# A change to a kernel

A Trainium2 kernel in Tile. Each change is traced through the code before it is run; then its result is given, and at the end why.

## The inputs

From the reference program:

~~~python
D_MODEL = 1024
BATCH = 1
SEQ = 256
DEPTH = 1
DEC_BATCH = 1
DEC_SEQ = 512
PAST_LEN = 128
PLE_DIM = 256
N_ATTN_HEADS = 8
ATTN_HEAD_DIM = 64
ATTN_WIDTH = N_ATTN_HEADS * ATTN_HEAD_DIM
DILATED_PATTERNS = ((128, 1), (512, 4), (2048, 16))
REL_BUCKETS = 32
REL_MAX_DISTANCE = 1024
SSD_HEADS = 8
SSD_HEAD_DIM = 64
SSD_INNER = SSD_HEADS * SSD_HEAD_DIM
SSD_GROUPS = 2
SSD_STATE = 128
SSD_CONV = 5
SSD_CHUNK = 128
CONV_DIM = SSD_INNER + 2 * SSD_GROUPS * SSD_STATE
MIX_WIDTH = ATTN_WIDTH + SSD_INNER
IN_PROJ = 3 * ATTN_WIDTH + SSD_INNER + CONV_DIM + 2 * SSD_HEADS
PROJ_SPLITS = (ATTN_WIDTH, 2 * ATTN_WIDTH, 3 * ATTN_WIDTH, 3 * ATTN_WIDTH + SSD_INNER, 3 * ATTN_WIDTH + SSD_INNER + CONV_DIM)
N_EXPERTS = 16
EXPERT_FF = 2816
CAPACITY_FACTOR = 2
EPS = 1e-6
kernel_name = 'hybrid_dilated_ssd_expert_choice_encoder'
_drawn_inputs = setup_inputs
def setup_inputs(seed: int = 0) -> dict:
    key = jax.random.key(seed)
    ks = jax.random.split(key, 24)
    f32 = jnp.float32
    nrm = lambda k, shape, scale: jax.random.normal(k, shape, f32) * scale
    gain = lambda k, shape: 1.0 + 0.05 * jax.random.normal(k, shape, f32)
    dt0 = jnp.exp(jax.random.uniform(ks[10], (DEPTH, 2, SSD_HEADS), f32, math.log(1e-3), math.log(1e-1)))
    return {
        'x_prompt': nrm(ks[0], (BATCH, SEQ, D_MODEL), 1.0),
        'x_sample': nrm(ks[1], (DEC_BATCH, DEC_SEQ, D_MODEL), 1.0),
        'p_prompt': nrm(ks[2], (DEPTH, BATCH, SEQ, PLE_DIM), 1.0),
        'p_sample': nrm(ks[3], (DEPTH, DEC_BATCH, DEC_SEQ, PLE_DIM), 1.0),
        'rel_bias': nrm(ks[4], (REL_BUCKETS, N_ATTN_HEADS), 0.2),
        'g_mix': gain(ks[5], (DEPTH, D_MODEL)),
        'w_in': nrm(ks[6], (DEPTH, D_MODEL, IN_PROJ), D_MODEL ** -0.5),
        'conv_w': nrm(ks[7], (DEPTH, SSD_CONV, CONV_DIM), SSD_CONV ** -0.5),
        'conv_b': nrm(ks[8], (DEPTH, CONV_DIM), 0.02),
        'dt_bias': dt0 + jnp.log(-jnp.expm1(-dt0)),
        'a_log': jnp.log(jax.random.uniform(ks[9], (DEPTH, 2, SSD_HEADS), f32, 1.0, 16.0)),
        'd_skip': gain(ks[11], (DEPTH, SSD_HEADS)),
        'g_ssd': gain(ks[12], (DEPTH, SSD_INNER)),
        'w_out': nrm(ks[13], (DEPTH, MIX_WIDTH, D_MODEL), MIX_WIDTH ** -0.5),
        'g_ffn': gain(ks[14], (DEPTH, D_MODEL)),
        'w_router': nrm(ks[15], (DEPTH, D_MODEL, N_EXPERTS), D_MODEL ** -0.5),
        'w_gate': nrm(ks[16], (DEPTH, N_EXPERTS, D_MODEL, EXPERT_FF), D_MODEL ** -0.5),
        'w_up': nrm(ks[17], (DEPTH, N_EXPERTS, D_MODEL, EXPERT_FF), D_MODEL ** -0.5),
        'w_down': nrm(ks[18], (DEPTH, N_EXPERTS, EXPERT_FF, D_MODEL), EXPERT_FF ** -0.5),
        'g_pg': gain(ks[19], (DEPTH, D_MODEL)),
        'w_pg': nrm(ks[20], (DEPTH, D_MODEL, D_MODEL), D_MODEL ** -0.5),
        'w_ple': nrm(ks[21], (DEPTH, PLE_DIM, D_MODEL), PLE_DIM ** -0.5),
        'g_ple': gain(ks[22], (DEPTH, D_MODEL)),
        'g_final': gain(ks[23], (D_MODEL,)),
    }
def setup_inputs(seed=0):
    import zlib
    import numpy as np
    out = dict(_drawn_inputs(seed))
    spreads = {}
    factors = {'rel_bias': 3.078, 'd_skip': 2.88, 'g_pg': 7.25, 'g_ple': 2.845, 'conv_b': 3.048}
    for name, (base, spread) in spreads.items():
        noise = np.random.default_rng([zlib.crc32(name.encode()), seed]).standard_normal(out[name].shape)
        drawn = base * np.exp(spread * noise) if base else spread * noise
        out[name] = __import__('jax').numpy.asarray(drawn.astype(out[name].dtype))
    for name, factor in factors.items():
        out[name] = (out[name] * factor).astype(out[name].dtype)
    return out
~~~

## The kernel

This version passes the check below. Parts that the changes do not touch are left out, as marked.

~~~python
import math
from contextlib import ExitStack, nullcontext
import numpy as np
import concourse.bass as bass
import concourse.tile as tile
from concourse import mybir
from concourse._compat import with_exitstack
F32 = mybir.dt.float32
BF16 = mybir.dt.bfloat16
F32R = mybir.dt.float32r
I32 = mybir.dt.int32
U32 = mybir.dt.uint32
AF = mybir.ActivationFunctionType
ALU = mybir.AluOpType
AX = mybir.AxisListType
PSUM = bass.MemoryType.PSUM
DRAM = bass.MemoryType.DRAM
P = 128
D = 1024
KD = D // P
NT = 6
T = NT * P
GROUPS = ((2, 4), (0, 2))
H = 8
HD = 64
W = 512
FF = 2816
NE = 16
CAPS = (64, 32)
NB = 3
FR = FF // 2
FC = FR // 4
DC = D // 4
KF = FR // P
PLE = 256
EPS = 1e-6
TD = 511
NEG = -1.0e30
class Group:
    def __init__(self, i):
        self.i = i
        self.t0, self.nt = GROUPS[i]
        self.n = self.nt * P
class Stream:
    def __init__(self, nc, items):
        self.nc, self.items = nc, items
        self.free_raw, self.free_pairs, self.raw, self.hl = [], [], {}, {}
        self.n_dma = self.n_split = self.n_use = 0
        self.retired, self.joining = None, (None, [])
        self.within = nullcontext
    def add(self, pool, n_raw, n_pairs=0):
        self.free_raw += [(pool, f"r{i}") for i in range(n_raw)]
        self.free_pairs += [((pool, f"h{i}"), (pool, f"l{i}")) for i in range(n_pairs)]
        self.pump()
    def join(self, pool):
        self.joining = pool, []
    def retire(self, pool):
        self.free_raw = [s for s in self.free_raw if s[0] is not pool]
        self.retired = pool
    def tile(self, slot, i, dtype):
        k, n = self.items[i][1:]
        t = slot[0].tile([P, 2048], dtype, tag=slot[1], bufs=1, name="ws")
        return t[:, :k * n].rearrange("p (k n) -> p k n", k=k)
    def pump(self):
        while self.free_raw and self.n_dma < len(self.items):
            s = self.free_raw.pop(0)
            t = self.tile(s, self.n_dma, F32)
            self.nc.sync.dma_start(t, self.items[self.n_dma][0])
            self.raw[self.n_dma] = t, s
            self.n_dma += 1
    def split(self):
        i = self.n_split
        if i >= self.n_dma or not self.free_pairs:
            return False
        pair = self.free_pairs.pop(0)
        hi, lo = (self.tile(s, i, F32R) for s in pair)
        raw, s = self.raw.pop(i)
        with self.within():
            self.nc.scalar.activation(hi, raw, AF.Copy)
        self.nc.vector.tensor_tensor(lo, raw, hi, op=ALU.subtract)
        self.hl[i] = (hi, lo), pair
        self.n_split += 1
        if s[0] is self.joining[0]:
            self.joining[1].append(s)
            if len(self.joining[1]) == 2:
                self.free_pairs.append(tuple(self.joining[1]))
                self.joining = None, []
        elif s[0] is not self.retired:
            self.free_raw.append(s)
        self.pump()
        return True
    def ahead(self, n):
        while self.n_split < self.n_use + n and self.split():
            pass
    def get(self):
        while self.n_split <= self.n_use:
            if not self.split():
                raise ValueError("no slot for the next weights")
        self.n_use += 1
        return self.n_use - 1, self.hl[self.n_use - 1][0]
    def free(self, i):
        self.free_pairs.append(self.hl.pop(i)[1])
class Feed:
    SLOT = FR
    def __init__(self, nc, items):
        self.nc, self.items = nc, items
        self.slots, self.held = [], {}
        self.n_dma = self.n_use = 0
    def add(self, pool, n):
        self.slots += [(pool, f"s{i}") for i in range(n)]
        self.pump()
    def tile(self, slot, n, dtype=F32):
        return slot[0].tile([P, self.SLOT], dtype, tag=slot[1], bufs=1, name="wf")[:, :n]
    def pump(self):
        while self.slots and self.n_dma < len(self.items):
            slot = self.slots.pop(0)
            src = self.items[self.n_dma]
            t = self.tile(slot, src.shape[-1])
            self.nc.sync.dma_start(t, src)
            self.held[self.n_dma] = t, slot
            self.n_dma += 1
    def get(self):
        self.n_use += 1
        return self.n_use - 1, self.held[self.n_use - 1][0]
    def free(self, i):
        self.slots.append(self.held.pop(i)[1])
        self.pump()
    def take(self, n, dtype=F32):
        return self.tile(self.slots.pop(0), n, dtype)
@with_exitstack
def block_kernel(ctx, tc, x_prompt, x_sample, p_prompt, p_sample, rel_bias, g_mix, w_in, conv_w, conv_b, dt_bias,
                 a_log, d_skip, g_ssd, w_out, g_ffn, w_router, w_gate, w_up, w_down, g_pg, w_pg, w_ple, g_ple,
                 g_final, c_masks, c_table, c_rows, y_prompt, y_sample):
    nc, E = tc.nc, mybir.EngineType
    S, Q = Group(0), Group(1)
    def rows(prompt, sample, t):
        return prompt[t * P:(t + 1) * P, :] if t < 2 else sample[(t - 2) * P:(t - 1) * P, :]
    x_rows = lambda t: rows(x_prompt[0], x_sample[0], t)
    p_rows = lambda t: rows(p_prompt[0, 0], p_sample[0, 0], t)
    N_B, N_C, N_D, PLE_A = 8, 11, 6, 4
    PAD_L, PAD_R = 88, 24
    y_rows = lambda t: rows(y_prompt[0], y_sample[0], t)
    def row_bcast(v, n):
        return bass.AP(tensor=v.tensor, offset=v.offset, ap=[[0, P], [1, n]])
    def pool(name, side):
        return tc.alloc_tile_pool(name=name, bufs=1, side=side, reuse_waits="tile")
    def cols(w, c0, n):
        return w[:, c0:c0 + n].rearrange("(k p) c -> p k c", p=P), w.shape[0] // P, n
    def halves(w, c0, n):
        k = 2048 // n
        return [cols(w[r:r + k * P, :], c0, n) for r in range(0, w.shape[0], k * P)]
    proj_xbc = [cols(w_in[0], 2048 + 256 * c, 256) for c in range(4)]
    proj_xbc.insert(1, cols(w_in[0], 3072, 16))
    proj_z = [cols(w_in[0], 1536 + 256 * c, 256) for c in range(2)]
    proj_q, proj_k, proj_v = ([cols(w_in[0], 512 * j + 256 * c, 256) for c in range(2)] for j in range(3))
    proj_o = [cols(w_out[0][r:r + 512, :], 512 * c, 512) for r in (512, 0) for c in range(2)]
    items = 2 * (proj_xbc + proj_z + proj_v + proj_q + proj_k) + proj_o
    items.append((w_ple[0].rearrange("(k p) c -> p k c", p=P), 2, D))
    ws = Stream(nc, items)
    def ups(e, r):
        return [w[0, e, P * k:P * (k + 1), FR * r:FR * (r + 1)] for k in range(KD) for w in (w_gate, w_up)]
    def downs(e, r):
        return [w_down[0, e, FR * r + P * k:FR * r + P * (k + 1), :] for k in range(KF)]
    def by_tile(ap):
        return ap.rearrange("p (k j c) -> p j k c", j=4, c=32)
    order = []
    for e in range(NE):
        for r in range(2):
            order += ups(e, r) + (downs(e - 1 + r, 1 - r) if e + r else [])
    order += downs(NE - 1, 1) + [w_pg[0][k * P:(k + 1) * P, :] for k in range(KD)]
    wf = Feed(nc, order)
    cpool = pool("consts", "left")
    w_a = pool("w_a", "left")
    mxa = pool("mxa", "left")
    mxs = pool("mxs", "left")
    dram = ctx.enter_context(tc.tile_pool(name="dram", bufs=1, space=DRAM))
    psum = ctx.enter_context(tc.tile_pool(name="psum", bufs=1, space=PSUM))
    def bank(tag, bufs):
        return psum.tile([P, 512], F32, tag=tag, bufs=bufs, name=tag)
    pA = lambda: bank("pA", 2)
    pB = lambda: bank("pB", 3)
    pT = lambda: bank("pT", 2)
    pO = lambda: bank("pO", 1)
    masks = cpool.tile([P, 6, P], F32, name="masks")
    ident, u_le, u_ge, m_gt, m_lt, ones = (masks[:, i, :] for i in range(6))
    mhalf = cpool.tile([P, 2], F32, name="mhalf")
    rowc = cpool.tile([P, 19], F32, name="rowc")
    feat = cpool.tile([P, 48], F32, name="feat")
    dtb = cpool.tile([P, 2 * H], F32, name="dtb")
    a_neg = cpool.tile([P, 2 * H], F32, name="a_neg")
    dsk = cpool.tile([P, H], F32, name="dsk")
    wr = cpool.tile([P, KD, NE], F32, name="wr")
    gates = cpool.tile([P, NB, NE], F32, name="gates")
    quart = cpool.tile([P, NB, NE], I32, name="quart")
    cpool.tile([P, PAD_L], F32, name="pad_l")
    tbl = dram.tile([H, 1024], F32, name="tbl")
    tbl_rep = dram.tile([H, P, 1024], F32, name="tbl_rep")
    for g in (S, Q):
        g.hn_d, g.acc_d = (dram.tile([4 * g.n, DC], F32, name=f"{x}{g.i}") for x in ("hn_d", "acc_d"))
        g.hn_rows, g.acc_rows = (x.rearrange("(t j) c -> t (j c)", j=4) for x in (g.hn_d, g.acc_d))
    latest, squares, halves_ = [], [], []
    def mm3(out, st, mv, first, last):
        (sh, sl), (mh, ml) = st, mv
        nc.tensor.matmul(out, lhsT=sh, rhs=mh, start=first, stop=False)
        nc.tensor.matmul(out, lhsT=sh, rhs=ml, start=False, stop=False)
        latest[:] = [nc.tensor.matmul(out, lhsT=sl, rhs=mh, start=False, stop=last)]
    def rstd_of(p, ss, n, width):
        r = p.tile([P, n], F32, tag="rstd", bufs=3, name="rstd")
        nc.vector.tensor_scalar(r, ss, 1.0 / width, EPS, op0=ALU.mult, op1=ALU.add)
        nc.gpsimd.tensor_tensor(r, r, mhalf[:, :n], op=ALU.pow)
        return r
    def sumsq(p, src, scr):
        ss = p.tile([P, 1], F32, tag="ss", bufs=3, name="ss")
        squares[:] = [nc.scalar.activation(scr, src, AF.Square, accum_out=ss)]
        return ss
    def transposes(src, k0, k, n=P, bank=None):
        p = (bank or pT)()
        for j in range(k):
            nc.tensor.transpose(p[:, j * n:(j + 1) * n], src[:, (k0 + j) * P:(k0 + j + 1) * P], ident[:n, :n])
        return p[:, :k * n].rearrange("p (j q) -> p j q", j=k)
    def split_to(hi, lo, src):
        halves_[:] = [nc.scalar.activation(hi, src, AF.Copy)]
        nc.vector.tensor_tensor(lo, src, hi, op=ALU.subtract)
    def heads(ap):
        return ap.rearrange("p (h e) -> p h e", e=HD)
    def bc(ap, n):
        return ap.unsqueeze(2).to_broadcast([ap.shape[0], ap.shape[1], n])
    pending, later = [], []
    def flush():
        due = pending + later
        pending.clear()
        later.clear()
        for f in due:
            g = f()
            if g:
                later.append(g)
    def drive(dense, side, per, keep=3):
        due = 0.0
        for unit, evac in dense:
            flush()
            due += per
            while due >= 1.0:
                due -= 1.0
                next(side, None)
            unit()
            pending.append(evac)
            ws.ahead(keep)
    def chain(*gens):
        for gn in gens:
            yield from gn
    def beside(*gens):
        gens = list(gens)
        while gens:
            for gn in gens[:]:
                if next(gn, gens) is gens:
                    gens.remove(gn)
            yield
    def norm(x, gm, scr):
        r = rstd_of(cpool, sumsq(cpool, x, scr), 1, D)
        nc.vector.scalar_tensor_tensor(x, x, r, gm, op0=ALU.mult, op1=ALU.mult)
    def turn_in(g, t, xn, k0, bank=None):
        h_ap, l_ap = g.hT(k0, slice(t * P, (t + 1) * P))
        split_to(h_ap, l_ap, transposes(xn, k0, 4, bank=bank))
    def feat_units(g, m_list, evac):
        st, tok = {}, slice(0, g.n)
        for u, (m, n) in enumerate(m_list):
            res = {}
            def unit(u=u, m=m, n=n, res=res):
                if u == 0:
                    st["i"], st["w"] = ws.get()
                wh, wl = st["w"]
                res["o"] = o = pA()[:n, :g.n]
                for k in range(KD):
                    mm3(o, (wh[:, k, m:m + n], wl[:, k, m:m + n]), g.hk(k, tok), k == 0, k == KD - 1)
                if u == len(m_list) - 1:
                    ws.free(st["i"])
            yield unit, lambda res=res, m=m: evac(m, res["o"])
    def tok_units(g, evac):
        st = {}
        for t in range(g.nt):
            res = {}
            def unit(t=t, res=res):
                if t == 0:
                    st["i"], st["w"] = ws.get()
                wh, wl = st["w"]
                res["o"] = o = pA()[:, :256]
                for k in range(KD):
                    mm3(o, g.hk(k, slice(t * P, (t + 1) * P)), (wh[:, k, :], wl[:, k, :]), k == 0, k == KD - 1)
                if t == g.nt - 1:
                    ws.free(st["i"])
            yield unit, lambda res=res, t=t: evac(t, res["o"])
    two = [(0, P), (P, P)]
    def units_xbc(g, late):
        def conv_evac(m, o, c):
            mt = 2 * c + m // P
            xp = g.xp[mt % 2]
            nc.scalar.activation(xp[:, 2:2 + g.n], o, AF.Copy)
            dst = g.xsT[:, mt, :] if mt < 4 else g.bcT[:, mt - 4, :]
            n = g.n
            nc.scalar.activation(dst, xp[:, 0:n], AF.Identity, scale=feat[:, mt:mt + 1], bias=feat[:, 40 + mt:41 + mt])
            for j in range(1, 5):
                nc.vector.scalar_tensor_tensor(dst, xp[:, j:j + n], feat[:, 8 * j + mt:8 * j + mt + 1], dst,
                                               op0=ALU.mult, op1=ALU.add)
            return None if late else lambda: nc.scalar.activation(dst, dst, AF.Silu) and None
        def dt_evac(m, o):
            raw = g.dtraw
            nc.scalar.activation(raw, o, AF.Copy)
            def rest():
                p = pT()
                for j in range(g.nt):
                    nc.tensor.transpose(p[:, j * 16:(j + 1) * 16], raw[:, j * P:(j + 1) * P], ident[:16, :16])
                nc.vector.tensor_tensor(g.dtr, p[:, :g.nt * 16].rearrange("p (j h) -> p j h", h=16),
                                        dtb.unsqueeze(1).to_broadcast([P, g.nt, 16]), op=ALU.add)
                g.dt_known = True
            return rest
        for b in range(2):
            nc.gpsimd.memset(g.xp[b][:, 0:2], 0.0)
            nc.gpsimd.memset(g.xp[b][:, g.n + 2:g.n + 4], 0.0)
        for c in range(4):
            yield from feat_units(g, two, lambda m, o, c=c: conv_evac(m, o, c))
            if c == 0:
                yield from feat_units(g, [(0, 16)], dt_evac)
    def units_z(g, func):
        for c in range(2):
            yield from tok_units(g, lambda t, o, c=c: (nc.scalar.activation(
                g.zs[:, t, c * 256:(c + 1) * 256], o, func), None)[1])
    def units_q(g):
        for c in range(2):
            yield from feat_units(g, two, lambda m, o, c=c: (nc.vector.tensor_scalar(
                g.qT[:, 2 * c + m // P, :], o, HD ** -0.5, None, op0=ALU.mult), None)[1])
    def units_k(g):
        for c in range(2):
            yield from feat_units(g, two, lambda m, o, c=c: (nc.scalar.activation(
                g.kT[:, 2 * c + m // P, :], o, AF.Copy), None)[1])
    def units_v(g):
        for c in range(2):
            yield from tok_units(g, lambda t, o, c=c: (nc.scalar.activation(
                g.v[:, t, c * 256:(c + 1) * 256], o, AF.Copy), None)[1])
    def steps_of_dt(g, q2):
        nt = g.nt
        u, s, s2, g.dtv, g.acl = (q2.tile([P, nt, 2 * H], F32, name=f"dt{i}") for i in range(5))
        while not g.dt_known:
            yield
        nc.scalar.activation(u, g.dtr, AF.Abs)
        nc.scalar.activation(u, u, AF.Exp, scale=-1.0)
        yield
        nc.vector.tensor_scalar(s, u, 2.0, None, op0=ALU.add)
        nc.vector.reciprocal(s, s)
        nc.vector.tensor_tensor(s, s, u, op=ALU.mult)
        nc.vector.tensor_tensor(s2, s, s, op=ALU.mult)
        nc.vector.tensor_scalar(u, s2, 1.0 / 17.0, None, op0=ALU.mult)
        yield
        for k in (15, 13, 11, 9, 7, 5, 3):
            nc.vector.scalar_tensor_tensor(u, u, 1.0 / k, s2, op0=ALU.add, op1=ALU.mult)
            if k == 9:
                yield
        nc.vector.scalar_tensor_tensor(u, u, 1.0, s, op0=ALU.add, op1=ALU.mult)
        yield
        nc.vector.tensor_scalar(g.dtr, g.dtr, 0.0, None, op0=ALU.max)
        nc.vector.scalar_tensor_tensor(g.dtv, u, 2.0, g.dtr, op0=ALU.mult, op1=ALU.add)
        nc.vector.tensor_tensor(g.acl, g.dtv, a_neg.unsqueeze(1).to_broadcast([P, nt, 2 * H]), op=ALU.mult)
    def ssd(g, q2):
        nt, n = g.nt, g.n
        tk = lambda t: slice(t * P, (t + 1) * P)
        dtv, acl = g.dtv, g.acl
        ddt = q2.tile([P, nt, 2 * H], F32, name="ddt")
        ad = q2.tile([P, 2, nt, 4, 32], F32, tag="ad", bufs=1, name="ad")
        gs = q2.tile([P, W], F32, name="gs")
        bt = q2.tile([P, nt, 2, P], F32, tag="bt", bufs=1, name="bt")
        nc.sync.dma_start(gs, row_bcast(g_ssd[0], W))
        nc.gpsimd.memset(ad, 0.0)
        def turn(t):
            p = pT()
            for j in range(4):
                nc.tensor.transpose(p[:, j * P:(j + 1) * P], g.xsT[:, j, tk(t)], ident)
            p2 = pT()
            for j in range(2):
                nc.tensor.transpose(p2[:, j * P:(j + 1) * P], g.bcT[:, j, tk(t)], ident)
            nc.scalar.activation(g.xs[:, t, :], p, AF.Copy)
            nc.vector.tensor_copy(bt[:, t], p2[:, :256].rearrange("p (g n) -> p g n", g=2))
# ... lines 381 to 390 left out
        sums = q2.tile([P, 3, nt, 2 * H], F32, name="sums")
# ... lines 392 to 402 left out
        vv = q2.tile([P, n], F32R, name="vv")
        xm = q2.tile([P, n], F32, tag="ad", bufs=1, name="xmv")
# ... lines 405 to 409 left out
        def decayed(step):
            out = []
            for d in range(2):
                t = step if d == 0 else nt - 1 - step
                xd = q2.tile([P, W], F32, tag="y", bufs=2, name="xd")
                nc.gpsimd.tensor_tensor(heads(xd), heads(g.xs[:, t, :]), bc(ddt[:, t, d * H:(d + 1) * H], HD),
                                        op=ALU.mult)
                out.append((d, t, xd))
            return out
        rts = {}
        def decays(t, k):
            out = []
            for d in range(2):
                r = q2.tile([P, 4, P], F32R, tag="rt", bufs=4 if nt > 2 else 2, name="rt")
                c0 = 2 + d * H + 4 * k
                for jj in range(4):
                    nc.scalar.activation(r[:, jj, :], xm[:, tk(t)], AF.Copy, scale=rowc[:, c0 + jj:c0 + jj + 1])
                out.append(r)
            rts[t, k] = out
# ... lines 429 to 431 left out
        for step in range(nt - 1):
            new = []
            for d, t, xd in ready:
# ... lines 435 to 438 left out
                h = q2.tile([P, W], F32, tag="hst", bufs=2 * (nt - 1), name="hst")
# ... lines 440 to 453 left out
        def gram(t):
            p = pB()
            for k in range(2):
                nc.tensor.matmul(p[:, k * P:(k + 1) * P], lhsT=g.bcT[:, k, tk(t)], rhs=g.bcT[:, 2 + k, tk(t)],
                                 start=True, stop=True)
            gt = q2.tile([P, 2, 2, P], F32, tag="gt", bufs=2, name="gt")
            pg = p[:, :256].rearrange("p (g n) -> p g n", g=2)
            for d, m in ((0, u_le), (1, u_ge)):
                nc.vector.tensor_tensor(gt[:, d], pg, m.unsqueeze(1).to_broadcast([P, 2, P]), op=ALU.mult)
            gts[t] = gt
        gram(0)
        yield
        for j in range(2 * nt + 4):
# ... lines 467 to 493 left out
            if t < nt:
                nt_, nk = divmod(j + 1, 2)
                e = q2.tile([P, 4, P], F32, tag="e", bufs=3 if nt > 2 else 2, name="e")
                ef = e.rearrange("p h s -> p (h s)")
                w = q2.tile([P, 4, P], F32, tag="w", bufs=3 if nt > 2 else 2, name="w")
# ... lines 499 to 501 left out
                w2 = q2.tile([P, 4, P], F32, tag="w2", bufs=2, name="w2")
# ... lines 503 to 510 left out
            if k == 0 and 0 <= tp_ < nt:
                y = q2.tile([P, W], F32, tag="y", bufs=2, name="y")
                tmp = q2.tile([P, nt * 256], F32, tag="bt", bufs=1, name="ytmp")[:, :W]
# ... lines 514 to 520 left out
            if k == 1 and 0 <= tp_ < nt:
                y = ys[tp_]
                tmp = q2.tile([P, nt * 256], F32, tag="bt", bufs=1, name="ytmp")[:, :W]
                ss = q2.tile([P, 2], F32, tag="ss2", bufs=2, name="ss2")
# ... lines 525 to 533 left out
    def attn(g, q2, look):
# ... lines 535 to 538 left out
        def stack(i, j):
            own, other = ((lo_, hi_), (hi_, lo_))[j]
            qs = q2.tile([P, n], F32R, tag="qs", bufs=depth, name="qs")
            k1 = q2.tile([P, n], F32R, tag="k1", bufs=depth, name="k1")
            k2 = q2.tile([P, n], F32R, tag="k2", bufs=depth, name="k2")
            ql = q2.tile([P, n], F32R, tag="ql", bufs=1, name="ql")
            s = q2.tile([P, wid], F32, tag="sk", bufs=depth, name="sk")
# ... lines 546 to 562 left out
        for s in range(len(slots) + 3):
# ... lines 564 to 589 left out
            if pl:
                lgs[s] = []
                for j in range(2):
                    lg = g.lg[s % 3][:, j, :]
                    st = q2.tile([P, 4], F32, tag="st", bufs=10, name="st")
# ... lines 595 to 615 left out
    def units_out(part, order, mp):
        wo, tiles = {}, {}
        def prep(g, t):
            if (g.i, t) not in tiles:
                src = g.xsT[:, :, t * P:(t + 1) * P] if part else transposes(g.om[t], 0, 4)
                tiles[g.i, t] = [mp.tile([P, 4, P], F32R, tag="m" + x, bufs=2, name="m" + x) for x in "hl"]
                split_to(*tiles[g.i, t], src)
# ... lines 623 to 640 left out
            def evac(g=g, t=t, c=c, u=u, res=res):
                s_ = slice(c * 512, (c + 1) * 512)
                xm = g.xm[t]
                nc.vector.tensor_tensor(xm[:, s_], xm[:, s_], res["p"], op=ALU.add)
                if part == 0 and all(x[:2] != (g, t) for x in order[u + 1:]):
                    to_route.append(router(g, t, xm))
            yield unit, evac
    to_route = []
    def router(g, t, xm):
        row = slice(t * P, (t + 1) * P)
        hn = fin.tile([P, D], F32, tag="hn", bufs=2, name="hn")
        r = rstd_of(wk, sumsq(wk, xm, hn), 1, D)
        xT = fin.tile([P, KD, P], F32, tag="xT", bufs=2, name="xT")
# ... lines 654 to 658 left out
        nc.scalar.activation(hn, hn, AF.Copy, scale=r)
# ... lines 660 to 664 left out
        st = wk.tile([P, 4], F32, tag="st3", bufs=2, name="st3")
        af = wk.tile([P, NE], F32, tag="af", bufs=2, name="af")
# ... lines 667 to 677 left out
    def routers():
        while True:
            if to_route:
                yield from to_route.pop(0)
            else:
                yield
    def top_k(r):
        n = NE if r < FIRST_Q else 32 + NE
        s_, a, b = slice(8 * r, 8 * r + 8), affs[r % 2][:n], affs[(r + 1) % 2][:n]
        nc.vector.max(vals[:n, s_], a)
        if r < ROUNDS - 1:
            nc.vector.match_replace(b, vals[:n, s_], a, -1.0)
        nc.vector.max_index(idx_u[:n, s_], vals[:n, s_], a)
    evs, pts = {}, {}
    def ple_turn():
        pes = [pw.tile([P, PLE], F32, name=f"pe{t}") for t in range(NT)]
        for t in PLE_ORDER:
            nc.sync.dma_start(pes[t], p_rows(t))
        yield
        for t in PLE_ORDER:
            pts[t] = [pw.tile([P, 2, P], F32R, name=f"pe{x}{t}") for x in "hl"]
            split_to(*pts[t], transposes(pes[t], 0, 2))
            yield
    def ple():
        wi, wp = ws.get()
        for t in PLE_ORDER:
            evs[t] = ev = xms.tile([P, D], F32, tag=f"x{t}", bufs=1, name="ev")
# ... lines 705 to 713 left out
    def ple_norm(t):
        ev = evs[t]
        with tc.issue_after(turned[-1].ins):
            ev_norm(ev)
    def ev_norm(ev):
        r = rstd_of(wk, sumsq(wk, ev, wk.tile([P, D], BF16, tag="a0", bufs=1, name="scr")), 1, D)
        nc.vector.scalar_tensor_tensor(ev, ev, r, gpl, op0=ALU.mult, op1=ALU.mult)
    for g, x in ((S, ""), (Q, "q")):
        g.xsT = mxs.tile([P, 4, g.n], F32, name="xsT" + x)
    Q.om = [mxa.tile([P, W], F32, name=f"omq{t}") for t in range(Q.nt)]
# ... lines 724 to 729 left out
    ht = [hts.tile([P, KD, S.n], F32R, name=f"h{i}") for i in range(2)]
    hq = [hqs.tile([P, KD, Q.n], F32R, name=f"hq{i}") for i in range(2)]
# ... lines 732 to 735 left out
    Q.qT = qkvq.tile([P, 4, Q.n], F32, name="qTq")
    Q.kT = qkvq.tile([P, 4, Q.n], F32, name="kTq")
    Q.v = qkvq.tile([P, Q.nt, W], F32, name="vq")
    Q.bcT = qtmp.tile([P, 4, Q.n], F32, name="bcTq")
    Q.zs = qtmp.tile([P, Q.nt, W], F32, name="zsq")
    Q.dtr = qtmp.tile([P, Q.nt, 2 * H], F32, name="dtrq")
    Q.xp = [qtmp.tile([P, Q.n + 4], F32, name=f"xpq{b}") for b in range(2)]
    Q.dtraw = qtmp.tile([16, Q.n], F32, name="dtrawq")
    gm = nrm.tile([P, D], F32, name="gm")
    def load_x(t):
        xt = nrm.tile([P, D], F32, tag="xt", bufs=2, name="xt")
        nc.sync.dma_start(xt, x_rows(t))
        return xt
    def norm_x(xt):
        norm(xt, gm, nrm.tile([P, D], F32, tag="scr", bufs=1, name="scr"))
    mview = c_masks.rearrange("p (m s) -> p m s", m=6)
    g_row = tp.tile([1, D], F32, name="g_row")
    one_row = tp.tile([1, P], F32, name="one_row")
# ... lines 754 to 756 left out
    fr = tp.tile([48, P], F32, name="fr")
# ... lines 758 to 763 left out
    warm = tp.tile([P, 2], F32, name="warm")
# ... lines 765 to 769 left out
    def setup():
        gf = tp.tile([KD, P], F32, name="gf")
        relb = tp.tile([33, H], F32, name="relb")
        ctab = tp.tile([33, 2 * TD + 1], F32, name="ctab")
        tb = tp.tile([H, 1024], F32, name="tb")
# ... lines 775 to 792 left out
        with tc.issue_after(latest[0].ins):
            nc.tensor.transpose(p[:, :KD], gf, ident[:KD, :KD])
        nc.vector.tensor_tensor(wr, wr, bc(p[:, :KD], NE), op=ALU.mult)
        with tc.issue_after(halves_[0].ins):
            nc.scalar.activation(a_neg, a_neg, AF.Exp)
        nc.vector.tensor_scalar(a_neg, a_neg, -1.0, None, op0=ALU.mult)
        for c0, n in ((0, 512), (512, 511)):
            p = pB()
            with tc.issue_after(latest[0].ins):
                nc.tensor.matmul(p[:H, :n], lhsT=relb, rhs=ctab[:, c0:c0 + n], start=True, stop=True)
            nc.vector.tensor_copy(tb[:, c0:c0 + n], p[:H, :n])
        nc.sync.dma_start(tbl, tb)
        yield
    def skews():
        for h in range(H):
            nc.sync.dma_start(tbl_rep[h], tbl[h:h + 1, :].to_broadcast([P, 1024]))
            yield
    def norm_s():
        for t in range(S.nt):
            xt = load_x(S.t0 + t)
            yield
            norm_x(xt)
            yield
            turn_in(S, t, xt, 0)
            turn_in(S, t, xt, 4)
            yield
    prep = setup()
    next(prep)
    for t in range(2):
        with tc.issue_after(gm_set.ins):
            norm_x(xq[t])
        turn_in(Q, t, xq[t], 0, (pT, pB)[t])
        turn_in(Q, t, xq[t], 4, (pT, pB)[t])
    second = squares[0].ins
    ws.within = lambda: tc.issue_after(second)
# ... lines 828 to 835 left out
    Q.xs = p2.tile([P, Q.nt, W], F32, name="xsq")
# ... lines 837 to 849 left out
    S.qT = skv.tile([P, 4, S.n], F32, name="qT")
    S.kT = skv.tile([P, 4, S.n], F32, name="kT")
    S.v = skv.tile([P, S.nt, W], F32, name="v")
    S.bcT = sbc.tile([P, 4, S.n], F32, name="bcT")
    S.dtr = sbc.tile([P, S.nt, 2 * H], F32, name="dtr")
    S.xp = [xps.tile([P, S.n + 4], F32, name=f"xp{b}") for b in range(2)]
    S.dtraw = xps.tile([16, S.n], F32, name="dtraw")
    p2 = pool("attq", "right")
    Q.lg = [p2.tile([P, 2, Q.n], F32, name=f"lgq{i}") for i in range(3)]
    Q.pt = p2.tile([P, 4, Q.n], F32, name="ptq")
# ... lines 860 to 872 left out
    S.zs = sst.tile([P, S.nt, W], F32, name="zs")
    S.xs = sst.tile([P, S.nt, W], F32, name="xs")
# ... lines 875 to 883 left out
    hts.release()
    wk = pool("work", "right")
    wk.tile([P, PAD_R], F32, name="pad_r")
    ROUNDS = CAPS[S.i] // 8
    FIRST_Q = ROUNDS - CAPS[Q.i] // 8
    S.row, Q.row = 0, 32
    affs = [wk.tile([32 + NE, S.n], F32, tag=f"a{i}", bufs=1, name="aff") for i in range(2)]
    vals = wk.tile([32 + NE, CAPS[S.i]], F32, name="vals")
    idx_u = wk.tile([32 + NE, CAPS[S.i]], U32, name="idxu")
    for a in affs:
        nc.gpsimd.memset(a, -1.0)
    xms = pool("xms", "right")
    for g in (S, Q):
        g.xm = [xms.tile([P, D], F32, tag=f"x{g.t0 + t}", bufs=1, name="xm") for t in range(g.nt)]
# ... lines 898 to 900 left out
    om = [oms.tile([P, 2, W], F32, tag=f"o{t}", bufs=1, name="om") for t in range(2)]
    S.om = [om[t // 2][:, t % 2] for t in range(S.nt)]
    at = pool("atts", "right")
    S.lg = [at.tile([P, 2, S.n], F32, name=f"lg{i}") for i in range(3)]
    S.pt = at.tile([P, 4, S.n], F32, name="pt")
    mix = attn(S, at, 1)
    every = [(g, t, c) for g in (S, Q) for t in range(g.nt) for c in range(2)]
    drive(units_out(4, every, at), mix, 1.5)
    for _ in mix:
        flush()
    flush()
    flush()
    at.release()
    skv.release()
    mxs.release()
    fin = pool("fin", "left")
    gff = fin.tile([P, D], F32, name="gff")
# ... lines 918 to 920 left out
    PLE_ORDER = (2, 3, 4, 5, 0, 1)
    ws.add(pw, 0, 1)
    turns = ple_turn()
    next(turns)
    wf.add(w_b, N_B)
    rts = routers()
    order = [(S, 0, 0), (S, 1, 0), (S, 0, 1), (S, 1, 1)] + [x for x in every if x[:2] not in ((S, 0), (S, 1))]
    units = units_out(0, order, fin)
    drive((next(units) for _ in range(8)), beside(rts, turns), 1.5, 3)
# ... lines 930 to 946 left out
    for _ in range(PLE_A):
        next(emb)
    sq, tq = slice(32, 32 + NE), slice(8 * FIRST_Q, 8 * ROUNDS)
    p, p_q = pO(), pB()
    for u, x in enumerate((idx_u, vals)):
        reps = wk.tile([32 + NE, NB, 4, 32], F32, tag="reps", bufs=2, name="reps")
        nc.vector.tensor_copy(reps[:NE, :2], x[:NE].rearrange("p (b t) -> p b t", b=2).unsqueeze(2).to_broadcast(
            [NE, 2, 4, 32]))
        nc.vector.tensor_copy(reps[sq, 2], x[sq, tq].unsqueeze(1).to_broadcast([NE, 4, 32]))
        flat = reps.rearrange("p b j t -> p b (j t)")
        for b in range(2):
            nc.tensor.transpose(p[:, 32 * u + NE * b:32 * u + NE * (b + 1)], flat[:NE, b], ident[:NE, :NE])
        nc.tensor.transpose(p_q[:, NE * u:NE * (u + 1)], flat[sq, 2], ident[sq, sq])
        for y, src in ((slice(0, 2), p[:, 32 * u:32 * u + 32].rearrange("p (b e) -> p b e", b=2)),
                       (2, p_q[:, NE * u:NE * (u + 1)])):
            if u:
                nc.vector.tensor_copy(gates[:, y], src)
            else:
                nc.vector.tensor_scalar(quart[:, y], src, 4.0, rowc[:, 18:19], op0=ALU.mult, op1=ALU.add)
    for _ in emb:
        pass
    w_a.release()
    w_c = pool("w_c", "left")
    exw = pool("experts", "left")
    of = (S, S, Q)
    xgs, xts, hts_, acc, pend = {}, {}, {}, {}, {}
    turned = []
    def gather(e):
        xgs[e] = [exw.tile([P, DC], F32, tag=f"xg{b}", bufs=1, name="xg") for b in range(NB)]
        for b in range(NB):
            nc.gpsimd.indirect_dma_start(out=xgs[e][b], out_offset=None, in_=of[b].hn_d,
                                         in_offset=bass.IndirectOffsetOnAxis(ap=quart[:, b, e:e + 1], axis=0))
    def turn_x(e):
        xts[e] = [exw.tile([P, DC], F32, tag=f"x{b}", bufs=2, name="xe") for b in range(NB)]
        for b in range(NB):
            turned.append(nc.vector.transpose(xts[e][b], xgs[e][b]))
    gather(0)
    wf.add(w_c, N_C)
    pw.release()
    w_d = pool("w_d", "right")
    wf.add(w_d, N_D)
    turn_x(0)
    def blocks(out, st, k, w, first, last, which=range(NB)):
        for b in which:
            for j in range(4):
                nc.tensor.matmul(out[b][32 * j:32 * j + 32], lhsT=st[b][:, 32 * k:32 * k + 32], rhs=w[:, j],
                                 start=first[b], stop=last, skip_group_check=True)
    def up(e, r):
        pg, pu = ([x()[:, :FC] for x in xs] for xs in ((pB, pB, pB), (pT, pT, pO)))
        for k in range(KD):
            for p in (pg, pu):
                i, w = wf.get()
                blocks([x.rearrange("p (k c) -> p k c", c=32) for x in p], xts[e], k, by_tile(w), [k == 0] * NB, k == KD - 1)
                wf.free(i)
        hts_[e, r] = [exw.tile([P, FR // 4], F32, tag=f"h{b}", bufs=2, name="ht") for b in range(NB)]
        for b in range(NB):
            sg = wk.tile([P, FC], F32, tag=f"a{b % 2}", bufs=1, name="sg")
            hv = exw.tile([P, FC], F32, tag="hv", bufs=2, name="hv")
            nc.scalar.activation(sg, pg[b], AF.Silu)
            nc.vector.tensor_tensor(hv, sg, pu[b], op=ALU.mult)
            nc.vector.transpose(hts_[e, r][b], hv)
    def down(e, r):
        if r == 0:
            two, one = pA(), pA()
            acc[e] = [two[:, :DC], two[:, DC:], one[:, :DC]]
        h = hts_.pop((e, r))
        def tile_of(k, w, which=range(NB)):
            first = r + k == 0
            blocks(acc[e], h, k, w.rearrange("p (j c) -> p j c", j=4), [first, False, first], r == 1 and k == KF - 1,
                   which)
        if (e, r) != (NE - 1, 1):
            for k in range(KF):
                i, w = wf.get()
                tile_of(k, w)
                wf.free(i)
            if r == 1:
                emit(e, (2, 0, 1))
            return
        got = [wf.get() for _ in range(KF)]
        for k in range(KF):
            tile_of(k, got[k][1], (2,))
        emit(e, (2,))
        for _ in range(2):
            keep.append([wf.slots.pop(0)])
        for k in range(KF):
            tile_of(k, got[k][1], (0, 1))
            wf.free(got[k][0])
            halve()
        emit(e, (0, 1))
    def emit(e, which):
        for b in which:
            ye = exw.tile([P, DC], F32, tag=f"ye{b}", bufs=1, name="ye")
            nc.scalar.activation(ye, acc[e][b], AF.Copy, scale=gates[:, b, e:e + 1])
            nc.gpsimd.indirect_dma_start(
                out=of[b].acc_d, out_offset=bass.IndirectOffsetOnAxis(ap=quart[:, b, e:e + 1], axis=0), in_=ye,
                in_offset=None, compute_op=ALU.add)
    wg, keep = [], []
    def halve():
        if len(wg) < KD and wf.n_dma == len(wf.items) and len(wf.slots) > 1:
            i, (w, slot) = len(wg), wf.held[len(wf.items) - KD + len(wg)]
            wg.append([wf.take(D, F32R) for _ in range(2)])
            split_to(*wg[i], w)
            wf.slots.append(wf.held.pop(len(wf.items) - KD + i)[1])
    gpl, gfi = (oms.tile([P, D], F32, tag=f"o{i}", bufs=1, name="g") for i in range(2))
    nc.sync.dma_start(gpl, row_bcast(g_ple[0], D))
    nc.sync.dma_start(gfi, row_bcast(g_final, D))
    for e in range(NE):
        if e + 1 < NE:
            gather(e + 1)
        for r in range(2):
            up(e, r)
            if r == 0 and e + 1 < NE:
                turn_x(e + 1)
                if 1 <= e <= NT:
# ... lines 1061 to 1063 left out
    gpg = oms.tile([P, D], F32, tag="o0", bufs=1, name="gpg")
    nc.sync.dma_start(gpg, row_bcast(g_pg[0], D))
    down(NE - 1, 1)
    while len(wg) < KD:
        halve()
    exw.release()
    q5 = pool("ph5", "left")
    xs5 = {}
    for x in keep:
        x.append(wf.slots.pop(0))
    def tail_prep(t):
        g = Q if t < 2 else S
        row = slice((t - g.t0) * P, (t - g.t0 + 1) * P)
        xt = wf.tile(keep[t % 2][0], D)
        nc.sync.dma_start(xt, g.acc_rows[row, :])
        xg = q5.tile([P, D], F32, tag="xg5", bufs=1, name="xg5")
        nc.vector.tensor_tensor(xg, xt, gpg, op=ALU.mult)
        xh, xl = (q5.tile([P, KD, P], F32R, tag="x" + t_, bufs=2, name="x5") for t_ in "hl")
        for k0 in (0, 4):
            split_to(xh[:, k0:k0 + 4, :], xl[:, k0:k0 + 4, :], transposes(xg, k0, 4))
        r = rstd_of(wk, sumsq(wk, xt, q5.tile([P, D], BF16, tag="scr5", bufs=1, name="scr5")), 1, D)
        xs5[t] = xt, evs[t], xh, xl, r
    tail_prep(0)
    for t in range(NT):
# ... lines 1088 to 1090 left out
        sg = wf.tile(keep[t % 2][1], D)
        for c in range(2):
            s_ = slice(c * 512, (c + 1) * 512)
            p = pA()
            for k in range(KD):
                mm3(p, (xh[:, k, :], xl[:, k, :]), [w[:, s_] for w in wg[k]], k == 0, k == KD - 1)
            nc.scalar.activation(sg[:, s_], p, AF.Sigmoid, scale=r)
            nc.vector.tensor_tensor(sg[:, s_], sg[:, s_], et[:, s_], op=ALU.mult)
            nc.vector.tensor_tensor(sg[:, s_], sg[:, s_], xt[:, s_], op=ALU.add)
        r = rstd_of(wk, sumsq(wk, sg, q5.tile([P, D], BF16, tag="scr5", bufs=1, name="scr5")), 1, D)
        for h in range(2):
            s_ = slice(h * 512, (h + 1) * 512)
            nc.vector.scalar_tensor_tensor(sg[:, s_], sg[:, s_], r, gfi[:, s_], op0=ALU.mult, op1=ALU.mult)
            nc.sync.dma_start(y_rows(t)[:, s_], sg[:, s_])
    for p in (w_d, w_b, oms, xms, wk):
        p.release()
    for p in (q5, w_c, cpool):
        p.release()
def _masks():
    i = np.arange(P)
    l, s = i[:, None], i[None, :]
    m = np.stack([l == s, l <= s, l >= s, l > s, l < s, np.ones((P, P), bool)], axis=1)
    return np.ascontiguousarray(m.reshape(P, 6 * P).astype(np.float32))
def _rows():
    r = np.arange(64)
    var = (r % 32 < 16).astype(np.float32)
    sel = (r[:, None] % 16 == np.arange(16)[None, :]).astype(np.float32)
    rows = np.concatenate([var[:, None], 1.0 - var[:, None], sel], axis=1)
    rows = np.concatenate([rows, np.zeros_like(rows)], axis=0)
    return np.ascontiguousarray(np.concatenate([rows, np.arange(P, dtype=np.float32)[:, None] // 32], axis=1))
def _table():
    d = np.arange(-TD, TD + 1)
    n = np.abs(d)
    half, exact, maxd = 16, 8, 1024
    large = exact + (np.log(np.maximum(n, 1) / exact) / math.log(maxd / exact) * (half - exact)).astype(np.int32)
    large = np.minimum(large, half - 1)
    b = np.where(d > 0, half, 0) + np.where(n < exact, n, large)
    count = (n <= 64).astype(int) + ((n % 4 == 0) & (n <= 256)) + ((n % 16 == 0) & (n <= 1024))
    t = np.zeros((33, d.size), np.float32)
    t[b, np.arange(d.size)] = 1.0
    t[32] = np.where(count > 0, np.log(np.maximum(count, 1)), NEG)
    return t
_INS = ['x_prompt', 'x_sample', 'p_prompt', 'p_sample', 'rel_bias', 'g_mix', 'w_in', 'conv_w', 'conv_b', 'dt_bias',
        'a_log', 'd_skip', 'g_ssd', 'w_out', 'g_ffn', 'w_router', 'w_gate', 'w_up', 'w_down', 'g_pg', 'w_pg', 'w_ple',
        'g_ple', 'g_final']
_OUTS = [((1, 256, 1024), 'float32'), ((1, 512, 1024), 'float32')]
def kernel(**inputs):
# ... lines 1138 to 1143 left out
    for name, a in given:
        arrays[f"in_{name}"] = a
        args.append(nc.dram_tensor(f"in_{name}", a.shape, mybir.dt.from_np(a.dtype), kind="ExternalInput").ap())
    for i, (shape, dtype) in enumerate(_OUTS):
        args.append(nc.dram_tensor(f"out_{i}", shape, mybir.dt.from_np(np.dtype(dtype)), kind="ExternalOutput").ap())
    with tile.TileContext(nc, schedule_with_timeline_sim=True) as tc:
        block_kernel(tc, *args)
    r = _run(nc, [arrays], core_ids=[0])
    return tuple(r.results[0][f"out_{i}"] for i in range(len(_OUTS)))
~~~

## The check

Each version is built for the chip and then run in the instruction-level simulator with its race detector on. The run must end, and the outputs must be finite and agree with the reference within bounds. A version can fail by a data race, a semaphore race, a deadlock, NaN or inf, wrong values, a read of memory that it has not written, or a refusal by the build. The simulator fills memory that was never written with NaN and refuses most reads of bytes that still belong to an earlier tile. Tile gives a tile its slot at its first write; tiles of one tag take their slots in the order in which the code first writes them, while other ready work may be reordered; a deadlock over slots is found when the kernel is built.

## Change 1, to the kernel above

~~~diff
--- before.py
+++ after.py
@@ -192,12 +192,13 @@
     wr = cpool.tile([P, KD, NE], F32, name="wr")
     gates = cpool.tile([P, NB, NE], F32, name="gates")
     quart = cpool.tile([P, NB, NE], I32, name="quart")
+    token = cpool.tile([P, 2, NE], I32, name="token")
     cpool.tile([P, PAD_L], F32, name="pad_l")
     tbl = dram.tile([H, 1024], F32, name="tbl")
     tbl_rep = dram.tile([H, P, 1024], F32, name="tbl_rep")
     for g in (S, Q):
-        g.hn_d, g.acc_d = (dram.tile([4 * g.n, DC], F32, name=f"{x}{g.i}") for x in ("hn_d", "acc_d"))
-        g.hn_rows, g.acc_rows = (x.rearrange("(t j) c -> t (j c)", j=4) for x in (g.hn_d, g.acc_d))
+        g.hn_rows, g.acc_rows = (dram.tile([g.n, D], F32, name=f"{x}{g.i}") for x in ("hn_d", "acc_d"))
+        g.hn_d, g.acc_d = (x.rearrange("t (j c) -> (t j) c", j=4) for x in (g.hn_rows, g.acc_rows))
     latest, squares, halves_ = [], [], []
     def mm3(out, st, mv, first, last):
         (sh, sl), (mh, ml) = st, mv
@@ -963,23 +964,43 @@
                 nc.vector.tensor_copy(gates[:, y], src)
             else:
                 nc.vector.tensor_scalar(quart[:, y], src, 4.0, rowc[:, 18:19], op0=ALU.mult, op1=ALU.add)
+    ids = wk.tile([32 + NE, CAPS[S.i]], F32, name="ids")
+    nc.vector.tensor_copy(ids[:NE], idx_u[:NE])
+    nc.vector.tensor_copy(ids[sq, :32], idx_u[sq, tq])
+    p = pB()
+    nc.tensor.transpose(p[:64, :NE], ids[:NE], ident[:NE, :NE])
+    nc.tensor.transpose(p[:32, NE:2 * NE], ids[sq, :32], ident[sq, sq])
+    for u, n in ((0, 64), (1, 32)):
+        nc.vector.tensor_scalar(token[:n, u], p[:n, NE * u:NE * (u + 1)], 1.0, None, op0=ALU.mult)
     for _ in emb:
         pass
     w_a.release()
     w_c = pool("w_c", "left")
     exw = pool("experts", "left")
     of = (S, S, Q)
+    rows_of = ((S, slice(0, 64)), (Q, slice(64, 96)))
     xgs, xts, hts_, acc, pend = {}, {}, {}, {}, {}
     turned = []
+    def fetch(out, src, at):
+        nc.gpsimd.indirect_dma_start(out=out, out_offset=None, in_=src,
+                                     in_offset=bass.IndirectOffsetOnAxis(ap=at, axis=0))
     def gather(e):
-        xgs[e] = [exw.tile([P, DC], F32, tag=f"xg{b}", bufs=1, name="xg") for b in range(NB)]
-        for b in range(NB):
-            nc.gpsimd.indirect_dma_start(out=xgs[e][b], out_offset=None, in_=of[b].hn_d,
-                                         in_offset=bass.IndirectOffsetOnAxis(ap=quart[:, b, e:e + 1], axis=0))
+        xgs[e] = exw.tile([P, D], F32, tag="xg" if e else "ye", bufs=1, name="xg")
+        if e == 0:
+            for b in range(NB):
+                fetch(xgs[e][:, b * DC:(b + 1) * DC], of[b].hn_d, quart[:, b, e:e + 1])
+        else:
+            for g, r in rows_of:
+                fetch(xgs[e][r], g.hn_rows, token[:r.stop - r.start, g.i, e:e + 1])
     def turn_x(e):
         xts[e] = [exw.tile([P, DC], F32, tag=f"x{b}", bufs=2, name="xe") for b in range(NB)]
         for b in range(NB):
-            turned.append(nc.vector.transpose(xts[e][b], xgs[e][b]))
+            if e == 0:
+                turned.append(nc.vector.transpose(xts[e][b], xgs[e][:, b * DC:(b + 1) * DC]))
+                continue
+            for j in range(4):
+                turned.append(nc.vector.transpose(xts[e][b][32 * j:32 * j + 32], xgs[e][32 * b:32 * b + 32,
+                                                                                     j * DC:(j + 1) * DC]))
     gather(0)
     wf.add(w_c, N_C)
     pw.release()
@@ -1001,7 +1022,7 @@
         hts_[e, r] = [exw.tile([P, FR // 4], F32, tag=f"h{b}", bufs=2, name="ht") for b in range(NB)]
         for b in range(NB):
             sg = wk.tile([P, FC], F32, tag=f"a{b % 2}", bufs=1, name="sg")
-            hv = exw.tile([P, FC], F32, tag="hv", bufs=2, name="hv")
+            hv = exw.tile([P, FC], F32, tag="hv", bufs=1, name="hv")
             nc.scalar.activation(sg, pg[b], AF.Silu)
             nc.vector.tensor_tensor(hv, sg, pu[b], op=ALU.mult)
             nc.vector.transpose(hts_[e, r][b], hv)
@@ -1033,13 +1054,27 @@
             wf.free(got[k][0])
             halve()
         emit(e, (0, 1))
+    def add_to(out, at, src):
+        nc.gpsimd.indirect_dma_start(out=out, out_offset=bass.IndirectOffsetOnAxis(ap=at, axis=0), in_=src,
+                                     in_offset=None, compute_op=ALU.add)
     def emit(e, which):
-        for b in which:
-            ye = exw.tile([P, DC], F32, tag=f"ye{b}", bufs=1, name="ye")
-            nc.scalar.activation(ye, acc[e][b], AF.Copy, scale=gates[:, b, e:e + 1])
-            nc.gpsimd.indirect_dma_start(
-                out=of[b].acc_d, out_offset=bass.IndirectOffsetOnAxis(ap=quart[:, b, e:e + 1], axis=0), in_=ye,
-                in_offset=None, compute_op=ALU.add)
+        if e not in yes:
+            yes[e] = exw.tile([P, D], F32, tag="ye", bufs=1, name="ye")
+        ye = yes[e]
+        if e == NE - 1:
+            for b in which:
+                s_ = slice(b * DC, (b + 1) * DC)
+                nc.scalar.activation(ye[:, s_], acc[e][b], AF.Copy, scale=gates[:, b, e:e + 1])
+                add_to(of[b].acc_d, quart[:, b, e:e + 1], ye[:, s_])
+            return
+        for b in range(NB):
+            for j in range(4):
+                q = slice(32 * j, 32 * j + 32)
+                nc.scalar.activation(ye[32 * b:32 * b + 32, j * DC:(j + 1) * DC], acc[e][b][q], AF.Copy,
+                                     scale=gates[q, b, e:e + 1])
+        for g, r in rows_of:
+            add_to(g.acc_rows, token[:r.stop - r.start, g.i, e:e + 1], ye[r])
+    yes = {}
     wg, keep = [], []
     def halve():
         if len(wg) < KD and wf.n_dma == len(wf.items) and len(wf.slots) > 1:
~~~

### Trace

1. The hunks in order.
- Adds `token`, [P, 2, NE] I32, in `cpool` on the left side.
- The DRAM tiles are now declared [g.n, D]; `hn_d` and `acc_d` become views `(t j) c`.
- Adds `ids` [48, 64] F32 in `wk`, one more `pB()` bank, two PE transposes and two DVE writes of `token`.
- `gather`: one [P, D] tile, tag "ye" for e = 0 and "xg" afterwards; for e > 0 whole rows fetched by `token`.
- `turn_x`: for e > 0, twelve DVE transposes from partitions 32b to partitions 32j.
- `hv` goes from `bufs=2` to 1.
- `emit`: one [P, D] tile of tag "ye" per expert; twelve ACT copies from PSUM partitions 32j to SBUF partitions 32b, then two scatter-adds by `token`. Expert 15 keeps the quarter layout.

2. DRAM views. Row t of [n, 1024] cut into four pieces of 256 gives row 4t + j of the view. The bytes match the old declaration, so `quart = 4·idx + p // 32` still addresses quarter j of token idx.

3. Is `ids` written before it is read? `ROUNDS` = 8, `FIRST_Q` = 8 − 4 = 4, `tq` = 32:64, `sq` = 32:48. `top_k` writes `idx_u[:16]` in all eight rounds (columns 0:64) and `idx_u[:48]` in rounds 4 to 7 (columns 32:64). The copies read `idx_u[:NE]` and `idx_u[sq, tq]`, both inside that. The transposes read `ids[:NE]` and `ids[sq, :32]`, exactly what the two copies wrote. Indices stay below 512 and are exact in fp32.

4. The transposes. Input [16, 64] gives `p[:64, :16]`; input [16, 32] at partition 32 with `ident[sq, sq]` gives `p[:32, 16:32]`. The first uses row tile 0, the second row tile 32, and both write one `pB()` bank on partitions 0 to 31. The Trainium skill's page "PSUM — Partial Sum Buffer" states that two TensorE writes from different row tiles of one tiling mode into one bank × quadrant collide, and that software must synchronise them. The existing code takes `p, p_q = pO(), pB()` and sends its `ident[sq, sq]` transposes to a separate bank; the new code does not. Tile gives two TensorE instructions queue order only, and no printed line puts a wait between these two. One doubt remains: the first output spans 64 partitions and the second 32, so the tile sizes may differ. Whether that counts as another tiling mode and serialises them, the Trainium skill does not say. The column ranges are disjoint, but disjoint columns do not avoid a bank collision. The second input is produced by a later DVE copy, and that wait does not imply the first transpose has finished. The suspicion stays open as a bank conflict.

5. `token`. u = 0 writes `token[:64, 0]`, u = 1 writes `token[:32, 1]`, each from the PSUM region written in step 4. Readers take `token[:64, S.i]` with `S.i` = 0 and `token[:32, Q.i]` with `Q.i` = 1: the same regions. One PSUM input, an SBUF I32 output: legal. `token[32b + t, 0, e]` is `idx_u[e, 32b + t]`, the same token as `quart[32j + t, b, e] // 4`, so gates and rows agree. The slots of "pB": `p_q` is released after its DVE reads, and two other slots exist.

6. `gather`. For e = 0 columns 0:768 are filled over all 128 partitions, and `turn_x(0)` reads b·256 to (b+1)·256 for b = 0, 1, 2. For e ≥ 1 S fills rows 0:64 and Q rows 64:96, with 64 and 32 indices. The Q indices start at partition 0 and the destination at 64; they are separate DMA operands. Rows 96:128 are never written; `turn_x` reads `32 * b:32 * b + 32` up to 96.

7. Values of `turn_x`. Old: partition 32j + t, column c held token t, feature 256j + c; the 32×32 block transpose gave partition 32j + f, column 32k + t. New: input `xgs[32b + t, 256j + c]` is the same element, and the output lands on partitions 32j. Take b = 1, j = 3: input partitions 32:64, columns 768:1024, output 96:128. Each operand spans 32 partitions starting on a quadrant, and there is one input, so the two-input quadrant hang cannot arise. `turned[-1]` remains a DVE instruction.

8. `emit` for e < 15. `acc[e][b][32j + t, c]` is output feature 256j + c of token t, copied to `ye[32b + t, 256j + c]`. The scale `gates[q, b, e]` starts on the input's partitions and is replicated over j by `reps`. For b = 2, j = 0: PSUM partitions 0:32 to SBUF 64:96. Whether ACT may write another quadrant than it reads, the Trainium skill does not say; this is a build risk without printed evidence. All three `acc` groups close before `emit`, since `down` calls it after the k loop at r = 1. The scatter reads `ye[0:64]` and `ye[64:96]`, all written. Indices of one expert's top-k are distinct for continuous inputs. Successive scatter-adds hit the same DRAM tile and reuse the single "ye" slot, which orders them.

9. Slots. "ye": `xgs[0]` first, released by `turn_x(0)`, then `yes[0]` … `yes[15]`. For e = 15 both `emit` calls share `yes[15]`, columns 512:768, then 0:512. "xg": `gather(1)` at e = 0, read by `turn_x(1)` after `up(0, 0)`; `gather(2)` is traced later and waits only on that read. `hv` with one slot: multiply then transpose on DVE per b, a chain with no cycle. The call to `down` in lines 1061 to 1063 is left out.

10. Space per partition. Old `exw`: xg 3072 + x 6144 + h 6·1408 = 8448 + hv 2816 + ye 3072 = 23552. New: xg 4096 + 6144 + 8448 + 1408 + ye 4096 = 24192, +640. `token` adds 128 and `ids` 256, 1024 bytes in all. The total cannot be formed, as pool lines are left out.

11. Weighing. Layouts, initialisation and slot order close by printed lines. Open are the two transposes into one bank, the quadrant-crossing ACT copies and the space. The transposes carry the most weight: a stated hardware rule applies, the neighbouring code keeps `p` and `p_q` apart, and nothing printed orders the new pair. A build refusal would come earlier but has no printed support. The forecast is a PSUM bank conflict at `p[:32, NE:2 * NE]`, tempered by the differing tile sizes.

Verdict before the run: it fails with a data race (chance of passing: 36 in 100).

### Result

The version failed with a data race.

~~~text
PsumBankConflict: PSUM bank conflict (core 0): PE WRITE(pB_4898) and the earlier PE WRITE(pB_4898) both use PSUM bank 0, partitions 0-31, and nothing orders them: the earlier instruction is PE instruction #2563 and engine PE is only synchronized with PE instructions through #2548. PSUM collision: two Tensor Engine matmuls from different row tiles (stationary operands at SBUF partitions 0 and 32, tiling mode 32x128) write the same PSUM bank quadrant (partitions 0-63 and 0-31) without ordering. The PE array runs different row tiles of one tiling mode concurrently; on trn2 this is NRT error 1004 (PSUM_COLLISION) at 4 or more fp32 columns per matmul and silently wrong sums at 1-2 columns.
Prior Instruction I-4899 :  PE Matmult wait:S[DVE_49]>=610 out=[dt.float32@pB_4898_set:[[512, 64], [1, 16]]] in=[dt.float32@masks_72_set:[[768, 16], [1, 16]], dt.float32@ids_4895_set:[[64, 16], [1, 64]]] start_tensor_calc=True stop_tensor_calc=True is_transpose=True tile_size=(32, 64) tile_position=(0, 0)  update:S[PE_49]++1
Current Instruction I-4900 :  PE Matmult wait:S[DVE_49]>=611 out=[dt.float32@pB_4898_set+16:[[512, 32], [1, 16]]] in=[dt.float32@masks_72_set+24608:[[768, 16], [1, 16]], dt.float32@ids_4895_set+2048:[[64, 16], [1, 32]]] start_tensor_calc=True stop_tensor_calc=True is_transpose=True tile_size=(32, 32) tile_position=(32, 0)  update:S[PE_49]++1
~~~

## Trying a fix

Step 4 found it: I-4899 (stationary partition 0) and I-4900 (partition 32), both mode 32x128, write `pB_4898`, bank 0, partitions 0-31; PE is synchronized only through #2548, not #2563. The second needs another bank: `p_q` already takes only row-tile-32 transposes and adds no slot.

~~~diff
--- before.py
+++ after.py
@@ -970,7 +970,7 @@
     p = pB()
     nc.tensor.transpose(p[:64, :NE], ids[:NE], ident[:NE, :NE])
-    nc.tensor.transpose(p[:32, NE:2 * NE], ids[sq, :32], ident[sq, sq])
-    for u, n in ((0, 64), (1, 32)):
-        nc.vector.tensor_scalar(token[:n, u], p[:n, NE * u:NE * (u + 1)], 1.0, None, op0=ALU.mult)
+    nc.tensor.transpose(p_q[:32, 2 * NE:3 * NE], ids[sq, :32], ident[sq, sq])
+    for u, n, src in ((0, 64, p[:64, :NE]), (1, 32, p_q[:32, 2 * NE:3 * NE])):
+        nc.vector.tensor_scalar(token[:n, u], src, 1.0, None, op0=ALU.mult)
     for _ in emb:
         pass
~~~

`p` and `p_q` are both live, so their banks differ, and each now sees one row tile. Columns 32:48 of `p_q` are unused, and Tile orders the new write against the DVE reads of that bank. `p_q` lives longer, so two of three "pB" slots are held until `token` is written; no bytes are added. The quadrant-crossing ACT copies and the row gathers and scatters run for the first time and carry most of the remaining risk. Chance of passing: 82 in 100.

The patched version passed the check.

The run confirms that the patch cures the fault: row tile 0 and row tile 32 no longer share a bank, and the layouts, gathers, scatter-adds and ACT copies of the change pass in the simulator (the patched version was not run on a chip). All of the change is kept. The new transpose into `p_q` waits for the earlier DVE reads of that bank, and `p_q` keeps its "pB" slot until `token` is written. The printed code shows no other place to mend.

## Why change 1 failed

The rule that decides stands in the Trainium skill's page "PSUM — Partial Sum Buffer": two TensorE writes from different row tiles of one tiling mode may not use one bank × quadrant at once, and software must order them. Before the change, `p, p_q = pO(), pB()` gave each row tile its own bank. By the skill page a chip returns error 1004 when two such writes of 16 columns are in flight together (not run on a chip).

The trace in hindsight. Step 4 decided it, with the right pair, bank sharing and partitions 0 to 31. Its doubt about tile sizes is settled by the message: the sizes do differ, yet both count as one tiling mode. The sums of step 10 recount to 23552, 24192 and 1024. The doubts of steps 8 and 10 are settled for the build, since the failing version was built and reached the simulator. The quadrant-crossing ACT copies also stand in the patched version, whose pass says nothing about the chip. Step 9 had the call to `down` in left-out lines, and step 10 lacked the pool lines; both said so.

To carry over. When a change adds PE transposes or matmuls whose SBUF operands start at different multiples of 32 partitions, check whether they run in one tiling mode and their outputs share a PSUM bank on the same quadrant. Disjoint columns and queue order do not separate them; a PSUM tile for each row tile does, and so does a wait of the second for the completion of the first.
